# A change to a kernel

A Trainium2 kernel in raw Bass. Each change is traced through the code before it is run; then its result is given, and at the end why.

## The inputs

From the reference program:

~~~python
D_MODEL = 1024
BATCH = 1
SEQ = 256
DEPTH = 2
N_MIXERS = 2
N_POOL_LAYERS = (DEPTH + 1) // 2
N_ATTN_LAYERS = DEPTH // 2
POOL_WINDOWS = (2, 4, 8, 16)
N_POOL_GROUPS = len(POOL_WINDOWS)
POOL_GROUP_DIM = D_MODEL // N_POOL_GROUPS
HEAD_DIM = 64
N_Q_HEADS = D_MODEL // HEAD_DIM
N_KV_HEADS = 4
GQA_GROUP = N_Q_HEADS // N_KV_HEADS
WINDOW = 128
BLOCK = 128
ROPE_THETA = 500000.0
ROT_DIM = HEAD_DIM // 4
D_FF = 2816
LN_EPS = 1e-5
DEEPNORM_ALPHA = (2 * DEPTH) ** 0.25
DEEPNORM_BETA = (8 * DEPTH) ** -0.25
NEG_INF = -1e30
kernel_name = "hybrid_pool_swa_sink_macaron_deepnorm"
_drawn_inputs = setup_inputs
def setup_inputs(seed: int = 0) -> dict:
    key = jax.random.key(seed)
    ks = jax.random.split(key, 16)
    f32 = jnp.float32
    D, F = D_MODEL, D_FF
    QKV = (N_Q_HEADS + 2 * N_KV_HEADS) * HEAD_DIM
    x = jax.random.normal(ks[0], (BATCH, SEQ, D), f32)
    offs = jax.random.randint(ks[1], (BATCH, 1), 0, 1024, dtype=jnp.int32)
    positions = jnp.arange(SEQ, dtype=jnp.int32)[None, :] + offs
    ln_g = 1.0 + 0.02 * jax.random.normal(ks[2], (DEPTH, 3, D), f32)
    ln_b = 0.02 * jax.random.normal(ks[3], (DEPTH, 3, D), f32)
    ffn_w_gate = jax.random.normal(ks[4], (DEPTH, 2, D, F), f32) * D ** -0.5
    ffn_w_up = jax.random.normal(ks[5], (DEPTH, 2, D, F), f32) * D ** -0.5
    ffn_w_down = jax.random.normal(ks[6], (DEPTH, 2, F, D), f32) * (F ** -0.5 * DEEPNORM_BETA)
    pool_w = jax.random.normal(ks[7], (N_POOL_LAYERS, N_POOL_GROUPS, POOL_GROUP_DIM, POOL_GROUP_DIM), f32) * (POOL_GROUP_DIM ** -0.5 * DEEPNORM_BETA)
    pool_b = 0.01 * jax.random.normal(ks[8], (N_POOL_LAYERS, D), f32)
    pool_scale = 1.0 + 0.1 * jax.random.normal(ks[9], (N_POOL_LAYERS, D), f32)
    attn_w_qkv = jax.random.normal(ks[10], (N_ATTN_LAYERS, D, QKV), f32) * D ** -0.5
    attn_b_qkv = 0.01 * jax.random.normal(ks[11], (N_ATTN_LAYERS, QKV), f32)
    attn_sinks = 0.5 * jax.random.normal(ks[12], (N_ATTN_LAYERS, N_Q_HEADS), f32)
    attn_w_o = jax.random.normal(ks[13], (N_ATTN_LAYERS, N_Q_HEADS * HEAD_DIM, D), f32) * ((N_Q_HEADS * HEAD_DIM) ** -0.5 * DEEPNORM_BETA)
    attn_b_o = 0.01 * jax.random.normal(ks[14], (N_ATTN_LAYERS, D), f32)
    return {"x": x, "positions": positions, "ln_g": ln_g, "ln_b": ln_b,
            "ffn_w_gate": ffn_w_gate, "ffn_w_up": ffn_w_up, "ffn_w_down": ffn_w_down,
            "pool_w": pool_w, "pool_b": pool_b, "pool_scale": pool_scale,
            "attn_w_qkv": attn_w_qkv, "attn_b_qkv": attn_b_qkv, "attn_sinks": attn_sinks,
            "attn_w_o": attn_w_o, "attn_b_o": attn_b_o}
def setup_inputs(seed=0):
    import zlib
    import numpy as np
    out = dict(_drawn_inputs(seed))
    spreads = {}
    factors = {'pool_b': 8.0, 'attn_b_qkv': 8.0, 'attn_sinks': 8.0, 'attn_b_o': 8.0}
    for name, (base, spread) in spreads.items():
        noise = np.random.default_rng([zlib.crc32(name.encode()), seed]).standard_normal(out[name].shape)
        drawn = base * np.exp(spread * noise) if base else spread * noise
        out[name] = __import__('jax').numpy.asarray(drawn.astype(out[name].dtype))
    for name, factor in factors.items():
        out[name] = (out[name] * factor).astype(out[name].dtype)
    return out
~~~

## The kernel

This version passes the check below. Parts that the changes do not touch are left out, as marked.

~~~python
import math
from contextlib import ExitStack
import numpy as np
import concourse.bass as bass
from concourse import mybir
P = 128
D = 1024
S = 256
F = 2816
KT = D // P
TT = S // P
UNITS = F // P
# ... lines 13 to 20 left out
GC = D // len(WINDOWS)
ALPHA = 4.0 ** 0.25
EPS = 1e-5
# ... lines 24 to 27 left out
POOL_UNITS = 2
WO_UNITS = 8
RAW_UNITS = 2
# ... lines 31 to 33 left out
D_POOL = UNITS
D_WO = 3 * UNITS + POOL_UNITS
X0 = [-2, UNITS - 4, 2 * UNITS - 6, 3 * UNITS - 8 + QKV_UNITS]
X_QKV = 3 * (UNITS - RAW_UNITS)
G_SLOTS = 2
D_SLOTS = 4
T_EVENT = {1: 1, 2: 2, 3: 3, 4: 4}
FFN_NORM = [0, 2, 3, 5]
FFN_EVENT = [0, 1, 2, 4]
QKV_EVENT = 3
def trunk_kernel(nc, x, positions, ln_g, ln_b, w_gate, w_up, w_down, pool_w, pool_b, pool_scale,
# ... lines 45 to 51 left out
    with ExitStack() as ctx:
        def sb(name, shape, dt=f32):
            return ctx.enter_context(nc.sbuf_tensor(name, shape, dt))
        def sem(name):
            return ctx.enter_context(nc.semaphore(name))
        raw_g = sb("raw_g", [P, 2, 2, 2048])
        raw_d = sb("raw_d", [P, 2, 2, 1024])
        g_hi = sb("g_hi", [P, G_SLOTS, 2048], f32r)
        g_lo = sb("g_lo", [P, G_SLOTS, 2048], f32r)
# ... lines 61 to 64 left out
        hT_hi = sb("hT_hi", [P, D_SLOTS, S], f32r)
        hT_lo = sb("hT_lo", [P, D_SLOTS, S], f32r)
        xn = sb("xn", [P, TT, D])
        ax = sb("ax", [P, TT, D])
# ... lines 69 to 71 left out
        gb = sb("gb", [P, 2, D])
# ... lines 73 to 76 left out
        stats = sb("stats", [P, 2, 6])
        mv = sb("mv", [P, 2, 2])
        rstd = sb("rstd", [P, 2, 2])
# ... lines 80 to 93 left out
        pT = [gb[:, i, :].rearrange("p (b h q) -> p b h q", b=2, h=4) for i in range(2)]
        ps = ctx.enter_context(nc.psum_tensor("ps", [P, 8, 512], f32))
        ACC = [[ps[:, 2 * t + h, :] for h in range(2)] for t in range(TT)]
        WORK = 4
# ... lines 98 to 100 left out
        g_hi_done = sem("g_hi_done")
        g_lo_done = sem("g_lo_done")
# ... lines 103 to 105 left out
        g_used = sem("g_used")
        d_used = sem("d_used")
        silu_done = sem("silu_done")
        hf_done = sem("hf_done")
        h_hi_done = sem("h_hi_done")
# ... lines 111 to 117 stand in the diff
        xf_lo_done = sem("xf_lo_done")
        xf_up_done = sem("xf_up_done")
        x_hi_done = sem("x_hi_done")
        x_lo_done = sem("x_lo_done")
        ax_done = sem("ax_done")
# ... lines 123 to 125 left out
        res_step = sem("res_step")
# ... lines 127 to 140 left out
        order = sem("dve_order")
        qkv_done = sem("qkv_done")
# ... lines 143 to 160 left out
        TASKS = [(g, n) for g in range(NKV) for n in range(TT)]
# ... lines 162 to 164 left out
        def raw_unit(G, half):
            c = raw_g[:, (G // 2) % 2, half, :].rearrange("p (k f) -> p k f", k=KT)
            return c[:, :, (G % 2) * P:(G % 2 + 1) * P]
        def raw_qkv(G, half):
            return raw_g[:, (G // 2) % 2, G % 2, half * 1024:(half + 1) * 1024].rearrange("p (k f) -> p k f", k=KT)
        def g_half(buf, X, half):
            return buf[:, X % G_SLOTS, half * 1024:(half + 1) * 1024].rearrange("p (k f) -> p k f", k=KT)
        def split_unit(f, u):
            return (X_QKV + u, G_QKV + u, raw_qkv) if f is None else (X0[f] + u, G0[f] + u, raw_unit)
# ... lines 174 to 179 stand in the diff
            gate_v = w_gate.rearrange("l i (k p) f -> (l i) p k f", p=P)
            up_v = w_up.rearrange("l i (k p) f -> (l i) p k f", p=P)
            down_v = w_down.rearrange("l i (u p) d -> (l i) p u d", p=P)
            qkv_v = w_qkv[0].rearrange("(k p) c -> p k c", p=P)
            wo_v = w_o[0].rearrange("(u p) d -> p u d", p=P)
            pool_v = pool_w[0].rearrange("g (k p) d -> p k g d", p=P)
            def load_gate_up(f, c, it=0):
                C = G0[f] // 2 + c
                if c == 2:
                    sp.wait_ge(g_used, G0[f] + RAW_UNITS)
                elif c > 2:
                    sp.wait_ge(g_lo_done, 2 * (X0[f] + 2 * c - 2) + 8 * it)
                elif f > 0:
                    sp.wait_ge(g_lo_done, 2 * (X0[f] + 2 * c))
# ... lines 194 to 196 left out
            def load_down(f, c, it=0):
                E = D0[f] // 2 + c
                after(sp, d_lo_done, 2 * (E - 1) + 4 * it)
                for m in range(2):
                    sp.dma_start(raw_d[:, E % 2, m, :], down_v[f, :, bass.ds(2 * c + m + 4 * it, 1), :].rearrange("p a d -> p (a d)")).then_inc(d_in[E % 2], 16)
            def load_d(E, srcs):
                after(sp, d_lo_done, 2 * (E - 1))
                for m, src in enumerate(srcs):
                    dst = raw_d[:, E % 2, m, :]
                    sp.dma_start(dst.rearrange("p (g d) -> p g d", g=4) if len(src.shape) == 3 else dst, src).then_inc(d_in[E % 2], 16)
            first = raw_g[:, 0, :, :].rearrange("p m (k f) -> p m k f", k=KT)
            for t in range(TT):
                sp.dma_start(xn[:, t, :], x[0, t * P:(t + 1) * P, :]).then_inc(x_in[t], 16)
                for m, w in enumerate((gate_v, up_v)):
                    sp.dma_start(first[:, m, :, t * P:(t + 1) * P], w[0, :, :, t * P:(t + 1) * P]).then_inc(unit0_in[m] if t == 0 else g_in[0], 16)
# ... lines 212 to 243 left out
        def _(gp):
            for j in range(HALF):
                gp.memset(invf[:, j:j + 1], float(np.float32(THETA) ** np.float32(-2.0 * j / ROT)))
            gp.memset(mhalf[:, :], -0.5).then_inc(consts, 1)
            gp.memset(kT[:, :, :, :], 0.0).then_inc(kz_done, 1)
            gp.wait_ge(g_used, 4)
            gp.dma_start(band[:, :, :], bands.rearrange("g p c -> p g c")).then_inc(band_in, 16)
            gp.dma_start(aux[:, 0:D], pool_scale[0:1, :].to_broadcast([P, D])).then_inc(aux_in, 16)
            gp.dma_start(aux[:, D:2 * D], pool_b[0:1, :].to_broadcast([P, D])).then_inc(aux_in, 16)
            gp.wait_ge(aux_in, 32)
            gp.tensor_tensor(aux[:, D:2 * D], aux[:, D:2 * D], aux[:, 0:D], ALU.mult).then_inc(bs_done, 1)
            def residual_mult(n, t):
                gp.wait_ge(xn_done, 4 * n + 2 * t + 2)
                gp.tensor_tensor(ax[:, t, :], xn[:, t, :], gb[:, 0, :], ALU.mult).then_inc(res_step, 1)
            def residual_add(step, t):
                gp.wait_ge(res_step, step + 3 + t)
                gp.tensor_tensor(ax[:, t, :], ax[:, t, :], gb[:, 1, :], ALU.add).then_inc(ax_done, 1)
            for n in range(6):
                if n > 0:
                    gp.wait_ge(ax_done, 2 * n + 2)
                if n == 4:
                    gp.wait_ge(oT_ps, len(TASKS))
                gp.dma_start(gb[:, 0, :], ln_g[n // 3, n % 3:n % 3 + 1, :].to_broadcast([P, D])).then_inc(gb_in, 16)
                gp.dma_start(gb[:, 1, :], ln_b[n // 3, n % 3:n % 3 + 1, :].to_broadcast([P, D])).then_inc(gb_in, 16)
                if n == 0:
                    for k in range(POOL_UNITS):
                        raw = raw_d[:, (D_POOL // 2) % 2, k, :]
                        if k == 0:
                            gp.wait_ge(d_in[(D_POOL // 2) % 2], 32 * (D_POOL // 4 + 1))
                        gp.tensor_tensor(raw, raw, aux[:, 0:D], ALU.mult).then_inc(d_scaled, 1)
                    gp.wait_ge(bs_done, 1)
                step = {0: 0, 3: 4}.get(n)
                if step is not None:
                    gp.wait_ge(gb_in, 32 * (n + 1))
                    gp.tensor_scalar(gb[:, :, :], gb[:, :, :], ALPHA, None, ALU.mult).then_inc(res_step, 1)
                    gp.wait_ge(res_step, step + 1)
                    if n == 3:
# ... lines 281 to 299 stand in the diff
                if n == 1:
                    gp.dma_start(aux[:, 0:1536], b_qkv[0:1, :].to_broadcast([P, 1536])).then_inc(aux_in, 16)
                    gp.dma_start(aux[:, 1536:2560], b_o[0:1, :].to_broadcast([P, D])).then_inc(aux_in, 16)
        def attention_act(act, g_split, d_split):
            def wo_split(k):
                d_split(D_WO + k)
# ... lines 306 to 331 left out
            def pT_copy(i):
                if TASKS[i][1] == 0:
                    act.wait_ge(pT_ps, i + 1)
                    if i == 0:
                        act.wait_ge(ax_done, 10)
# ... lines 337 to 371 left out
        def _(act):
            def g_split(f, u, it=0):
                X, G, src = split_unit(f, u)
                act.wait_ge(g_in[(G // 2) % 2], 32 * (G // 4 + 1) + 32 * it)
                after(act, g_used, (G0[f] + u - 3 if f is not None and u < 4 else G - 1) + 4 * it)
                for half in range(2):
                    act.activation(g_half(g_hi, X, half), src(G, half), ACT.Copy).then_inc(g_hi_done, 1)
            def d_split(E, it=0):
                if E == 0:
                    act.wait_ge(unit0_in[2], 16)
                else:
                    act.wait_ge(d_in[(E // 2) % 2], 32 * (E // 4 + 1) + 32 * it)
                after(act, d_used, E - D_SLOTS + 1 + 4 * it)
                act.activation(d_hi[:, E % D_SLOTS, :], raw_d[:, (E // 2) % 2, E % 2, :], ACT.Copy).then_inc(d_hi_done, 1)
            def silu_of(f, u, it=0):
                act.wait_ge(g_used, G0[f] + u + 1 + 4 * it)
                act.activation(silu[:, u % 2, :], ps[:, WORK + u % 2, 0:S], ACT.Silu).then_inc(silu_done, 1)
            def h_hi_of(f, u, it=0):
# ... lines 390 to 400 stand in the diff
                if u + 1 < UNITS:
                    d_split(D0[f] + u + 1, it)
            def channel_major(e):
                for t in range(TT):
                    act.wait_ge(tr_done, 4 * e + 2 * t + 2)
                    bank = ps[:, WORK + 3, :].rearrange("p (k s) -> p k s", k=4)
                    if e == 0:
                        act.activation(xf[:, t, 4:8, :], bank, ACT.Copy).then_inc(xf_up_done, 4)
                    else:
# ... lines 410 to 418 stand in the diff
                for q, ready in enumerate((xf_lo_done, xf_up_done)):
                    act.wait_ge(ready, 8 * e + 4 * t + 4)
                    act.activation(xT_hi[:, 4 * q:4 * q + 4, t * P:(t + 1) * P], xf[:, t, 4 * q:4 * q + 4, :], ACT.Copy).then_inc(x_hi_done, 1)
            act.dma_start(cst[:, 0, :], masks[0]).then_inc(ident_in, 16)
            act.dma_start(lnrow[:, 0, :], ln_g.rearrange("l n (k p) -> (l n k) p", p=P)).then_inc(small_in, 16)
# ... lines 424 to 429 left out
            channel_major(0)
            for f in range(FFNS):
                d_split(D0[f])
# ... lines 433 to 438 left out
                with act.Fori(0, (UNITS - 6) // 4) as it:
                    for u in range(4, 8):
                        unit(f, u, it)
                for u in range(UNITS - 2, UNITS):
                    unit(f, u)
                if f == 0:
                    for k in range(POOL_UNITS):
                        act.wait_ge(d_scaled, k + 1)
                        d_split(D_POOL + k)
                    for c in range(KT // 2):
                        act.wait_ge(u_done, c + 1)
# ... lines 450 to 459 stand in the diff
                    channel_major(QKV_EVENT)
                    attention_act(act, g_split, d_split)
                    g_split(3, RAW_UNITS)
                    channel_major(4)
        def rotary_tables(dve, link):
# ... lines 465 to 467 left out
            for i in range(4):
                grid = 2.0 ** (9 + 11 * i)
                part = math.floor(turn * grid) / grid if i < 3 else float(np.float32(turn))
                parts.append(part)
                turn -= part
            A = [ang[:, i] for i in range(8)]
            magic = 1.5 * 2.0 ** 23
            link(dve.tensor_copy(ang[:, 7, :, 0], pos_i[:, :]))
            link(dve.tensor_tensor(A[0], ang[:, 7, :, 0:1].to_broadcast([P, TT, HALF]),
                                   invf[:, :].rearrange("p (a j) -> p a j", a=1).to_broadcast([P, TT, HALF]), ALU.mult))
# ... lines 478 to 491 left out
        def attention_dve(dve, link, note, g_split, d_split):
# ... lines 493 to 500 left out
            def chunk(c, t):
                dve.wait_ge(qkv_done, 2 * c + t + 1)
                src = ps[:, (2 * c + t) % 4, :]
# ... lines 504 to 518 left out
            def scores(i):
                g, n = TASKS[i]
                s = sc[i % 2]
                if n == 0:
                    dve.wait_ge(s_done, i + 1)
                    after(dve, pT_ps, i - 1)
                    ins = dve.tensor_tensor(s[:, :, :], ps[:, WORK, :].rearrange("p (h j) -> p h j", h=4),
# ... lines 526 to 536 left out
                dve.tensor_scalar(st[:, 1, :], st[:, 5, :], -1.0, None, ALU.mult).then_inc(m_done, 1)
            def probabilities(i):
# ... lines 539 to 542 left out
                dve.tensor_tensor(sc[i % 2][:, :, :], sc[i % 2][:, :, :], st[:, 0, :].rearrange("p (h a) -> p h a", a=1).to_broadcast([P, 4, P]), ALU.mult).then_inc(p_done, 1)
            def pT_masked(i):
                if TASKS[i][1] == 1:
                    dve.wait_ge(pT_ps, i + 1)
                    src = ps[:, WORK + 2, :].rearrange("p (h q) -> p h q", h=4)
                    dve.tensor_tensor(pT[i % 2][:, 1], src, cst[:, 3:4, :].to_broadcast([P, 4, P]), ALU.mult)
                    dve.tensor_tensor(pT[i % 2][:, 0], src, prevT[:, :, :].to_broadcast([P, 4, P]), ALU.mult).then_inc(pT_v, 1)
            def o_lo(i):
# ... lines 551 to 553 left out
                for e, rows in enumerate((slice(0, HD), slice(HD, P))):
                    last = dve.tensor_tensor(xT_lo[rows, 2 * g:2 * g + 2, n * P:(n + 1) * P], bank[rows, :, e, :],
                                             xT_hi[rows, 2 * g:2 * g + 2, n * P:(n + 1) * P].bitcast(f32), ALU.subtract)
                last.then_inc(oT_lo_done, 1)
            dve.wait_ge(sin_done, 1)
            link(dve.tensor_scalar(rot[:, :, 2, :], rot[:, :, 1, :], -1.0, None, ALU.mult))
            dve.wait_ge(aux_in, 64)
            dve.wait_ge(cst_in, 16)
            dve.wait_ge(x_lo_done, 4 * QKV_EVENT + 4)
            link(dve.tensor_scalar(prevT[:, 0, :], cst[:, 3, :], -1.0, 1.0, ALU.mult, ALU.add))
            chunk(0, 0)
            g_split(None, 2)
            chunk(0, 1)
            g_split(None, 3)
# ... lines 568 to 573 stand in the diff
            scores(0)
            for i in range(len(TASKS)):
                probabilities(i)
                if i >= 1:
                    o_lo(i - 1)
# ... lines 579 to 584 left out
                if i >= 2:
                    d_split(D_WO + i)
            o_lo(len(TASKS) - 1)
        @block.vector
        def _(dve):
            count = [0]
            def note(ins):
                count[0] += 1
                ins.then_inc(order, 1)
                return count[0]
            def link(ins):
                dve.wait_ge(order, note(ins))
            def g_split(f, u, it=0, halves=(0, 1)):
# ... lines 598 to 605 stand in the diff
                dve.tensor_tensor(d_lo[:, E % D_SLOTS, :], raw_d[:, (E // 2) % 2, E % 2, :], d_hi[:, E % D_SLOTS, :].bitcast(f32), ALU.subtract).then_inc(d_lo_done, 1)
            def h_of(f, u, it=0):
                dve.wait_ge(silu_done, UNITS * f + u + 1 + 4 * it)
                dve.tensor_tensor(hf[:, u % 2, :], silu[:, u % 2, :], ps[:, WORK + u % 2, S:2 * S], ALU.mult).then_inc(hf_done, 1)
            def h_lo_of(f, u, it=0):
                dve.wait_ge(h_hi_done, UNITS * f + u + 1 + 4 * it)
# ... lines 612 to 622 stand in the diff
                if u + 1 < UNITS:
                    d_split(D0[f] + u + 1, it)
                if f == 0 and u in (2, 3):
                    dve.tensor_scalar(ax[:, u - 2, :], xn[:, u - 2, :], ALPHA, None, ALU.mult).then_inc(ax_done, 1)
# ... lines 627 to 653 stand in the diff
                for h in range(2):
                    dve.scalar_tensor_tensor(xn[:, t, HALVES[h]], xn[:, t, HALVES[h]], mv[:, t, 0:1], gb[:, 0, HALVES[h]],
                                             ALU.subtract, ALU.mult).then_inc(xn_done, 1)
                dve.wait_ge(rstd_done, 2 * n + t + 1)
                for h in range(2):
                    dve.wait_ge(xn_done, 4 * n + 2 * t + h + 1)
                    dve.scalar_tensor_tensor(xn[:, t, HALVES[h]], xn[:, t, HALVES[h]], rstd[:, t, 1:2], gb[:, 1, HALVES[h]],
                                             ALU.mult, ALU.add).then_inc(y_done, 1)
            def channel_major(e, t):
                dve.wait_ge(tr_done, 4 * e + 2 * t + 1)
                bank = ps[:, WORK + 2, :].rearrange("p (k s) -> p k s", k=4)
                if e == 0:
                    dve.tensor_copy(xf[:, t, 0:4, :], bank).then_inc(xf_lo_done, 4)
                else:
                    for k in range(4):
                        dve.tensor_scalar(xf[:, t, k, :], bank[:, k, :], lnT[:, 0, e, k:k + 1], lnT[:, 1, e, k:k + 1], ALU.mult, ALU.add).then_inc(xf_lo_done, 1)
            def x_lo(e, t):
                for q in range(2):
                    dve.wait_ge(x_hi_done, 4 * e + 2 * t + q + 1)
                    at = slice(4 * q, 4 * q + 4), slice(t * P, (t + 1) * P)
                    dve.tensor_tensor(xT_lo[:, at[0], at[1]], xf[:, t, at[0], :], xT_hi[:, at[0], at[1]].bitcast(f32),
                                      ALU.subtract).then_inc(x_lo_done, 1)
            def residual(n, t):
                if t == 0:
                    dve.wait_ge(gb_in, 32 * (n + 1))
                dve.wait_ge(xn_done, 4 * n + 2 * t + 2)
                link(dve.scalar_tensor_tensor(ax[:, t, :], xn[:, t, :], ALPHA, gb[:, 0, :], ALU.mult, ALU.mult))
                dve.scalar_tensor_tensor(ax[:, t, :], gb[:, 1, :], ALPHA, ax[:, t, :], ALU.mult, ALU.add).then_inc(ax_done, 1)
            for t in range(TT):
                channel_major(0, t)
            for t in range(TT):
                x_lo(0, t)
            for f in range(FFNS):
                d_split(D0[f])
                for u in range(4):
# ... lines 689 to 692 left out
                    if f == 0 and u == 2:
                        rotary_tables(dve, link)
                with dve.Fori(0, (UNITS - 6) // 4) as it:
                    for u in range(4, 8):
                        unit(f, u, it)
# ... lines 698 to 736 stand in the diff
        def pool_pe(pe, three):
            pe.wait_ge(band_in, 16)
            pe.wait_ge(hf_done, UNITS)
            for t in range(TT):
                for c in range(KT // 2):
                    for k in (2 * c, 2 * c + 1):
                        b = band[:, k // 2, :]
                        o = ps[:, WORK + c, (k % 2) * S:(k % 2 + 1) * S]
                        if k % 4 == 0:
                            pe.wait_ge(xn_done, 2 * t + k // 4 + 1)
                        if t == 0:
                            last = pe.matmul(o, xn[:, 0, k * P:(k + 1) * P], b[:, 0:S], start=k % 2 == 0, stop=False)
                            if k == 0:
                                last.then_inc(d_used, 1)
                        else:
                            last = pe.matmul(o[:, P:S], xn[:, 1, k * P:(k + 1) * P], b[:, S:S + P], start=False, stop=k % 2 == 1)
                    if t == 1:
                        last.then_inc(u_done, 1)
            for t in range(TT):
                for g in range(len(WINDOWS)):
                    for j in range(2):
                        k, E = 2 * g + j, D_POOL + j
                        if t == 0:
                            pe.wait_ge(u_lo_done, g + 1)
                            if g == 0:
                                pe.wait_ge(d_lo_done, E + 1)
                        tok = slice(t * P, (t + 1) * P)
                        w_hi, w_lo = (b[:, E % D_SLOTS, g * GC:(g + 1) * GC] for b in (d_hi, d_lo))
                        last = three(ACC[t][g // 2][:, (g % 2) * GC:(g % 2 + 1) * GC], xT_hi[:, k, tok], xT_lo[:, k, tok],
# ... lines 766 to 772 stand in the diff
                X = X_QKV + 2 * c + half
                bank = ps[:, (2 * c + t) % 4, :]
                tok = slice(t * P, (t + 1) * P)
                if part != 1:
                    if c == 0:
                        pe.wait_ge(x_hi_done, 4 * e + 2 * t + half + 1)
                    if c == 2 and half == 0:
                        pe.wait_ge(qkv_sb, t + 1)
                    for j in range(4):
                        if t == 0 and j % 2 == 0:
                            pe.wait_ge(g_lo_done, 2 * X + j // 2 + 1)
                        w_hi, w_lo = (b[:, X % G_SLOTS, 512 * j:512 * (j + 1)] for b in (g_hi, g_lo))
                        k = 4 * half + j
                        ins = pe.matmul(bank, xT_hi[:, k, tok], w_hi, start=k == 0, stop=False)
                        if j == 0 and (used or d_counted):
                            ins.then_inc(d_used if d_counted else g_used, 1)
                        pe.matmul(bank, xT_hi[:, k, tok], w_lo, start=False, stop=False)
                if part != 0:
                    if c == 0:
                        pe.wait_ge(x_lo_done, 4 * e + 2 * t + half + 1)
                    for j in range(4):
                        k = 4 * half + j
                        last = pe.matmul(bank, xT_lo[:, k, tok], g_hi[:, X % G_SLOTS, 512 * j:512 * (j + 1)], start=False, stop=k == KT - 1)
                    return last
            def to_channels(c, t, used=False):
# ... lines 798 to 804 left out
                for j in range(4):
                    src = kd[:, t, j, :, :].rearrange("p e d -> p (e d)") if c == 0 else xn[:, t, 512 * (c - 1) + P * j:512 * (c - 1) + P * (j + 1)]
                    last = pe.transpose(ps[:, (2 if c == 2 else WORK + 2) + t, P * j:P * (j + 1)], src, ident)
                    if j == 0 and used:
                        last.then_inc(g_used, 1)
                last.then_inc(qkT_ps, 1)
            def scores(i):
# ... lines 812 to 817 left out
                for h in range(4):
# ... lines 819 to 821 left out
                    last = pe.matmul(o, qT[:, head // 2, n * P:(n + 1) * P], kT[:, g, head % 2, keys], start=True, stop=True)
                last.then_inc(s_done, 1)
            def probs_T(i):
# ... lines 825 to 827 left out
                for h in range(4):
                    last = pe.transpose(ps[:, WORK + 2, P * h:P * (h + 1)], sc[i % 2][:, h, :], ident)
                last.then_inc(pT_ps, 1)
            def values(i):
# ... lines 832 to 837 left out
                v = [vd[:, t, g, :, :].rearrange("p e d -> p (e d)") for t in range(TT)]
                if i == 0:
                    pe.wait_ge(qkT_done, 4)
                if n == 1:
                    ins = pe.matmul(o, v[0], prev, start=True, stop=False)
                    if i == 1:
                        ins.then_inc(g_used, 1)
                pe.matmul(o, v[n], own, start=n == 0, stop=True).then_inc(oT_ps, 1)
            def wo(k, ts=(0, 1)):
                if ts[0] == 0:
                    pe.wait_ge(oT_lo_done, 2 * (k // 2) + (2 if ts[-1] == 1 else 1))
                    if k == 0:
                        pe.wait_ge(qkT_done, 6)
                else:
# ... lines 852 to 864 stand in the diff
            to_channels(0, 0)
            qkv(1, 1, 1).then_inc(qkv_done, 1)
            to_channels(0, 1, used=True)
            to_channels(1, 0)
            qkv(2, 0, 0)
            scores(0)
            to_channels(1, 1)
            qkv(2, 0, 1).then_inc(g_used, 1)
            for i in range(len(TASKS)):
# ... lines 874 to 881 left out
                if i < 2:
                    qkv(2, 1, i).then_inc(qkv_done, 1)
# ... lines 884 to 893 left out
        def _(pe):
            ident = cst[:, 0, :]
            def three(out_, l_hi, l_lo, r_hi, r_lo, start, stop):
# ... lines 897 to 899 left out
            def gate_up_raw(f, u, t, ms=(0, 1)):
                e, G = FFN_EVENT[f], G0[f] + u
                if f > 0 and u == 0 and t == 0 or f == 0 and u == 1 and t == 0 and ms[0] == 0:
                    pe.wait_ge(g_in[(G // 2) % 2], 32 * (G // 4 + 1))
                for m in ms:
                    if f == 0 and u == 0 and t == 0:
                        pe.wait_ge(unit0_in[m], 16)
                    for i, k in enumerate((0, 4, 1, 5, 2, 6, 3, 7) if f > 0 else range(KT)):
                        if m == 0 and u == 0:
                            pe.wait_ge((xf_lo_done, xf_up_done)[k // 4], 8 * e + 4 * t + k % 4 + 1)
                        last = pe.matmul(ps[:, WORK + u % 2, m * S + t * P:m * S + (t + 1) * P], raw_unit(G, m)[:, k, :],
                                         xf[:, t, k, :], start=i == 0, stop=i == KT - 1)
                if t == TT - 1:
                    last.then_inc(g_used, 1)
            def gate_up(f, u, it=0):
                X = X0[f] + u
                pe.wait_ge(g_lo_done, 2 * X + 2 + 8 * it)
                pe.wait_ge(hf_done, UNITS * f + u - 1 + 4 * it)
                for m in range(2):
                    for k in range(KT):
                        if u == RAW_UNITS and m == 0 and k == 0:
                            pe.wait_ge(x_lo_done, 4 * FFN_EVENT[f] + 4)
                        w_hi, w_lo = g_half(g_hi, X, m)[:, k, :], g_half(g_lo, X, m)[:, k, :]
# ... lines 923 to 946 stand in the diff
                for q in range(2):
                    pe.wait_ge(*((xn_done, 4 * e + 2 * t + q + 1) if e > 0 else (x_in[t], 16)))
                    after(pe, (xf_lo_done, xf_up_done)[q], 8 * e + 4 * t)
                    for k in range(4 * q, 4 * q + 4):
                        last = pe.transpose(ps[:, WORK + 2 + q, (k % 4) * P:(k % 4 + 1) * P], xn[:, t, k * P:(k + 1) * P], ident)
                        if k == 0 and used:
                            last.then_inc(d_used, used)
                    last.then_inc(tr_done, 1)
            pe.wait_ge(ident_in, 16)
            for f in range(FFNS):
# ... lines 957 to 964 left out
                if f == 0:
                    pe.wait_ge(small_in, 64)
                    pe.wait_ge(xf_up_done, 8)
                    for a in range(2):
                        last = pe.transpose(ps[:, 7, 48 * a:48 * (a + 1)], lnrow[:, a, :], ident[0:48, 0:48])
                    last.then_inc(lnT_ps, 1)
                ffn_down(f, 0)
                with pe.Fori(0, (UNITS - 6) // 4) as it:
                    for u in range(2, 6):
                        gate_up(f, u, it)
                        ffn_down(f, u - 1, it=it)
                last_u = UNITS - 4
                gate_up(f, last_u)
                ffn_down(f, last_u - 1)
                gate_up(f, last_u + 1)
                ffn_down(f, last_u, (0,))
                gate_up(f, last_u + 2)
                ffn_down(f, last_u + 1, (0,))
                gate_up(f, last_u + 3)
# ... lines 984 to 997 stand in the diff
    full = np.zeros((4, S, S), np.float64)
    for g, win in enumerate(WINDOWS):
        for s in range(S):
            lo = max(s + 1 - win, 0)
            full[g, lo:s + 1, s] = 1.0 / (s + 1 - lo)
# ... lines 1003 to 1008 left out
def kernel(**inputs):
# ... lines 1010 to 1014 left out
    for name, a in named:
        a = np.ascontiguousarray(a)
        arrays[f"in_{name}"] = a
        args.append(nc.dram_tensor(f"in_{name}", a.shape, mybir.dt.from_np(a.dtype), kind="ExternalInput").ap())
    args.append(nc.dram_tensor("out_y", (1, S, D), mybir.dt.float32, kind="ExternalOutput").ap())
# ... lines 1020 to 1022 left out
~~~

## The check

Each version is built for the chip and then run in the instruction-level simulator with its race detector on. The run must end, and the outputs must be finite and agree with the reference within bounds. A version can fail by a data race, a semaphore race, a deadlock, NaN or inf, wrong values, a read of memory that it has not written, or a refusal by the build. The simulator fills memory that was never written with NaN and refuses most reads of bytes that still belong to an earlier tile.

## Change 1, to the kernel above

~~~diff
--- before.py
+++ after.py
@@ -111,7 +111,6 @@
         h_lo_done = sem("h_lo_done")
         acc_done = sem("acc_done")
         stat_done = sem("stat_done")
-        var_done = sem("var_done")
         rstd_done = sem("rstd_done")
         xn_done = sem("xn_done")
         tr_done = sem("tr_done")
@@ -174,6 +173,14 @@
         two_banks = ps[:, WORK:WORK + 2, :].rearrange("p b (h j) -> p (b h) j", h=2)
         rtmp = xf[:, 1, 0:2, :].rearrange("p a (h j) -> p a h j", h=8)
         prevT = xf[:, 1, 2:3, :]
+        def next_split(f, u, it):
+            if 1 <= u < UNITS - 2:
+                return f, u + 2, it
+            if f == 2 and u == UNITS - 2:
+                return None, 0
+            if f < 2 and u == UNITS - 1:
+                return f + 1, RAW_UNITS
+            return None
         block = ctx.enter_context(nc.Block())
         @block.sync
         def _(sp):
@@ -281,19 +288,15 @@
                         gp.wait_ge(aux_in, 64)
                     gp.tensor_tensor(gb[:, 1, :], gb[:, 1, :], aux[:, D:2 * D] if n == 0 else aux[:, 1536:2560], ALU.add).then_inc(res_step, 1)
                     gp.wait_ge(res_step, step + 2)
-                if n == 3:
-                    X, G, src = split_unit(None, 1)
-                    gp.wait_ge(g_hi_done, 2 * X + 1)
-                    gp.wait_ge(g_lo_done, 2 * X)
-                    gp.tensor_tensor(g_half(g_lo, X, 0), src(G, 0), g_half(g_hi, X, 0).bitcast(f32), ALU.subtract).then_inc(g_lo_done, 1)
                 for t in range(TT):
                     gp.wait_ge(stat_done, 2 * n + t + 1)
-                    gp.tensor_scalar(rstd[:, t, 0:1], mv[:, t, 1:2], EPS, None, ALU.add).then_inc(var_done, 1)
-                    gp.wait_ge(var_done, 2 * n + t + 1)
                     gp.tensor_tensor(rstd[:, t, 1:2], rstd[:, t, 0:1], mhalf[:, :], ALU.pow).then_inc(rstd_done, 1)
                     if step is not None and t == 0:
                         residual_mult(n, 0)
-                if step is not None:
+                        if n == 3:
+                            residual_add(step, 0)
+                if n == 0:
+                    gp.wait_ge(xn_done, 4)
                     residual_add(step, 0)
                     residual_mult(n, 1)
                     residual_add(step, 1)
@@ -390,11 +393,12 @@
                 act.wait_ge(hf_done, UNITS * f + u + 1 + 4 * it)
                 act.activation(hT_hi[:, (D0[f] + u) % D_SLOTS, :], hf[:, u % 2, :], ACT.Copy).then_inc(h_hi_done, 1)
             def unit(f, u, it=0):
+                ahead = next_split(f, u, it)
+                if ahead and u == UNITS - 1:
+                    g_split(*ahead)
                 silu_of(f, u, it)
-                if 1 <= u < UNITS - 2:
-                    g_split(f, u + 2, it)
-                elif f == 2 and u == UNITS - 2:
-                    g_split(None, 0)
+                if ahead and u < UNITS - 1:
+                    g_split(*ahead)
                 h_hi_of(f, u, it)
                 if f == 0 and u == 0:
                     g_split(0, RAW_UNITS)
@@ -410,9 +414,9 @@
                         for k in range(4, 8):
                             act.activation(xf[:, t, k, :], bank[:, k - 4, :], ACT.Identity, bias=lnT[:, 1, e, k:k + 1],
                                            scale=lnT[:, 0, e, k:k + 1]).then_inc(xf_up_done, 1)
-                    if e == QKV_EVENT:
+                    if e > 0:
                         x_hi(e, t)
-                if e != QKV_EVENT:
+                if e == 0:
                     for t in range(TT):
                         x_hi(e, t)
             def x_hi(e, t):
@@ -450,10 +454,8 @@
                         for k in (2 * c, 2 * c + 1):
                             last = act.activation(xT_hi[:, k, :], ps[:, WORK + c, (k % 2) * S:(k % 2 + 1) * S], ACT.Copy, scale=lnT[:, 0, 0, k:k + 1])
                         last.then_inc(u_hi_done, 1)
-                    g_split(1, RAW_UNITS)
                     channel_major(1)
                 if f == 1:
-                    g_split(2, RAW_UNITS)
                     channel_major(2)
                 if f == 2:
                     g_split(None, 1)
@@ -568,6 +570,10 @@
             d_split(D_WO)
             d_split(D_WO + 1)
             g_split(None, 4)
+            dve.wait_ge(res_step, 6)
+            dve.wait_ge(ax_done, 9)
+            link(dve.tensor_tensor(ax[:, 1, :], xn[:, 1, :], gb[:, 0, :], ALU.mult))
+            dve.tensor_tensor(ax[:, 1, :], ax[:, 1, :], gb[:, 1, :], ALU.add).then_inc(ax_done, 1)
             chunk(1, 0)
             chunk(1, 1)
             g_split(None, 5)
@@ -598,8 +604,6 @@
                 X, G, src = split_unit(f, u)
                 for half in halves:
                     dve.wait_ge(g_hi_done, 2 * X + half + 1 + 8 * it)
-                    if halves == (1,):
-                        dve.wait_ge(g_lo_done, 2 * X + 1)
                     dve.tensor_tensor(g_half(g_lo, X, half), src(G, half), g_half(g_hi, X, half).bitcast(f32), ALU.subtract).then_inc(g_lo_done, 1)
             def d_split(E, it=0):
                 dve.wait_ge(d_hi_done, E + 1 + 4 * it)
@@ -612,11 +616,12 @@
                 slot = (D0[f] + u) % D_SLOTS
                 dve.tensor_tensor(hT_lo[:, slot, :], hf[:, u % 2, :], hT_hi[:, slot, :].bitcast(f32), ALU.subtract).then_inc(h_lo_done, 1)
             def unit(f, u, it=0):
+                ahead = next_split(f, u, it)
+                if ahead and u == UNITS - 1:
+                    g_split(*ahead)
                 h_of(f, u, it)
-                if 1 <= u < UNITS - 2:
-                    g_split(f, u + 2, it)
-                elif f == 2 and u == UNITS - 2:
-                    g_split(None, 0)
+                if ahead and u < UNITS - 1:
+                    g_split(*ahead)
                 h_lo_of(f, u, it)
                 if f == 0 and u == 0:
                     g_split(0, RAW_UNITS)
@@ -627,27 +632,48 @@
                 elif u in (2, 3):
                     residual(FFN_EVENT[f], u - 2)
             HALVES = [slice(512 * h, 512 * (h + 1)) for h in range(2)]
-            def statistics(n, t, coef, early=None):
-                for h in range(2):
-                    dve.wait_ge(acc_done, 4 * n + 2 * t + h + 1)
-                    link(dve.scalar_tensor_tensor(xn[:, t, HALVES[h]], ACC[t][h], coef, ax[:, t, HALVES[h]], ALU.mult, ALU.add))
-                    last = dve.bn_stats(stats[:, h, :], xn[:, t, HALVES[h]])
-                    if h == 0:
-                        note(last)
-                        if early:
-                            early()
-                link(last)
-                dve.bn_aggr(mv[:, t, :], stats[:, :, :].rearrange("p a b -> p (a b)")).then_inc(stat_done, 1)
-            def normalise(n, t, coef, filler=None, early=None):
-                statistics(n, t, coef, early)
-                if filler:
-                    filler(t)
+            def residual_sum(n, t, h, coef):
+                dve.wait_ge(acc_done, 4 * n + 2 * t + h + 1)
+                return note(dve.scalar_tensor_tensor(xn[:, t, HALVES[h]], ACC[t][h], coef, ax[:, t, HALVES[h]], ALU.mult, ALU.add))
+            def half_statistics(t, h, summed):
+                dve.wait_ge(order, summed)
+                return note(dve.bn_stats(stats[:, h, :], xn[:, t, HALVES[h]]))
+            def variance(t, counted):
+                dve.wait_ge(order, counted)
+                link(dve.bn_aggr(mv[:, t, :], stats[:, :, :].rearrange("p a b -> p (a b)")))
+                dve.tensor_scalar(rstd[:, t, 0:1], mv[:, t, 1:2], EPS, None, ALU.add).then_inc(stat_done, 1)
+            def normalise(n, t):
                 dve.wait_ge(rstd_done, 2 * n + t + 1)
                 for h in range(2):
                     dve.tensor_scalar(xn[:, t, HALVES[h]], xn[:, t, HALVES[h]], mv[:, t, 0:1], rstd[:, t, 1:2],
                                       ALU.subtract, ALU.mult).then_inc(xn_done, 1)
+            def layer_norm(n, coef, e=None, ready=None, behind_first=None, early_lo=False):
+                if ready:
+                    ready(0)
+                half_statistics(0, 0, residual_sum(n, 0, 0, coef))
+                variance(0, half_statistics(0, 1, residual_sum(n, 0, 1, coef)))
+                if ready:
+                    ready(1)
+                first = residual_sum(n, 1, 0, coef)
+                normalise(n, 0)
+                if e is not None:
+                    channel_major(e, 0)
+                if behind_first:
+                    behind_first()
+                half_statistics(1, 0, first)
+                variance(1, half_statistics(1, 1, residual_sum(n, 1, 1, coef)))
+                if early_lo:
+                    x_lo(e, 0)
+                normalise(n, 1)
+                if e is not None:
+                    channel_major(e, 1)
+                    for t in range(1 if early_lo else 0, TT):
+                        x_lo(e, t)
             def normalise_out(n, t, coef):
-                statistics(n, t, coef)
+                sums = [residual_sum(n, t, 0, coef)]
+                half_statistics(t, 0, sums[0])
+                sums.append(residual_sum(n, t, 1, coef))
+                variance(t, half_statistics(t, 1, sums[1]))
                 if t == 0:
                     dve.wait_ge(gb_in, 32 * (n + 1))
                 dve.wait_ge(stat_done, 2 * n + t + 1)
@@ -698,39 +724,24 @@
                 for u in range(UNITS - 2, UNITS):
                     unit(f, u)
                 if f == 0:
-                    for t in range(TT):
-                        normalise(0, t, 0.5, filler=lambda t: d_split(D_POOL + t))
+                    layer_norm(0, 0.5)
+                    for j in range(POOL_UNITS):
+                        d_split(D_POOL + j)
                     for c in range(KT // 2):
                         dve.wait_ge(u_hi_done, c + 1)
                         for k in (2 * c, 2 * c + 1):
                             last = dve.scalar_tensor_tensor(xT_lo[:, k, :], ps[:, WORK + c, (k % 2) * S:(k % 2 + 1) * S], lnT[:, 0, 0, k:k + 1],
                                                             xT_hi[:, k, :].bitcast(f32), ALU.mult, ALU.subtract)
                         last.then_inc(u_lo_done, 1)
-                    for t in range(TT):
-                        dve.wait_ge(ax_done, 2 + t + 1)
-                        normalise(1, t, 1.0, filler=lambda t: g_split(1, RAW_UNITS, halves=(t,)))
-                        channel_major(1, t)
-                    for t in range(TT):
-                        x_lo(1, t)
+                    layer_norm(1, 1.0, 1, ready=lambda t: dve.wait_ge(ax_done, 2 + t + 1))
                 elif f == 1:
-                    for t in range(TT):
-                        normalise(2, t, 0.5, filler=lambda t: g_split(2, RAW_UNITS, halves=(t,)))
-                        channel_major(2, t)
-                    for t in range(TT):
-                        x_lo(2, t)
+                    layer_norm(2, 0.5, 2)
                 elif f == 2:
-                    normalise(3, 0, 0.5, filler=lambda t: g_split(None, 1, halves=(1,)))
-                    channel_major(QKV_EVENT, 0)
-                    normalise(3, 1, 0.5, early=lambda: x_lo(QKV_EVENT, 0))
-                    channel_major(QKV_EVENT, 1)
-                    x_lo(QKV_EVENT, 1)
+                    g_split(None, 1, halves=(0,))
+                    layer_norm(3, 0.5, QKV_EVENT, behind_first=lambda: g_split(None, 1, halves=(1,)), early_lo=True)
                     attention_dve(dve, link, note, g_split, d_split)
-                    for t in range(TT):
-                        dve.wait_ge(ax_done, 8 + t + 1)
-                        normalise(4, t, 1.0, filler=lambda t: g_split(3, RAW_UNITS, halves=(t,)))
-                        channel_major(4, t)
-                    for t in range(TT):
-                        x_lo(4, t)
+                    layer_norm(4, 1.0, 4, ready=lambda t: dve.wait_ge(ax_done, 8 + t + 1))
+                    g_split(3, RAW_UNITS)
                 else:
                     for t in range(TT):
                         normalise_out(5, t, 0.5)
@@ -766,7 +777,7 @@
                                      w_hi, w_lo, j == 0, j == 1)
                     if g % 2 == 1:
                         last.then_inc(acc_done, 1)
-        def attention_pe(pe, three, down, transposes, rest_of_ffn):
+        def attention_pe(pe, three, down, transposes):
             ident = cst[:, 0, :]
             e = QKV_EVENT
             def qkv(c, half, t, used=False, part=None, d_counted=False):
@@ -852,13 +863,15 @@
                     pe.wait_ge(oT_lo_done, 2 * (k // 2) + 2)
                 down(D_WO + k, xT_hi[:, k, :], xT_lo[:, k, :], ts, k == 0, k == WO_UNITS - 1)
             transposes(e, 0)
-            rest_of_ffn()
-            qkv(0, 0, 0, d_counted=True)
+            qkv(0, 0, 0, part=0, d_counted=True)
             qkv(0, 1, 0, part=0)
+            qkv(0, 0, 0, part=1)
+            qkv(0, 1, 0, part=1).then_inc(qkv_done, 1)
             transposes(e, 1)
-            qkv(0, 1, 0, part=1).then_inc(qkv_done, 1)
-            qkv(0, 0, 1).then_inc(g_used, 1)
-            qkv(0, 1, 1).then_inc(qkv_done, 1)
+            qkv(0, 0, 1, part=0)
+            qkv(0, 1, 1, part=0)
+            qkv(0, 0, 1, part=1).then_inc(g_used, 1)
+            qkv(0, 1, 1, part=1).then_inc(qkv_done, 1)
             qkv(1, 0, 0, used=True)
             qkv(1, 0, 1).then_inc(g_used, 1)
             qkv(1, 1, 0).then_inc(qkv_done, 1)
@@ -923,24 +936,24 @@
                         last = three(ps[:, WORK + u % 2, m * S:(m + 1) * S], w_hi, w_lo,
                                      xT_hi[:, k, :], xT_lo[:, k, :], k == 0, k == KT - 1)
                 last.then_inc(g_used, 1)
-            def down(E, l_hi, l_lo, ts, first, final, it=0):
+            def down(E, l_hi, l_lo, ts, first, final, it=0, hs=(0, 1)):
                 if ts[0] == 0:
                     pe.wait_ge(d_lo_done, E + 1 + 4 * it)
                 for t in ts:
-                    for h in range(2):
+                    for h in hs:
                         w_hi, w_lo = (b[:, E % D_SLOTS, 512 * h:512 * (h + 1)] for b in (d_hi, d_lo))
                         tok = slice(t * P, (t + 1) * P)
                         last = three(ACC[t][h], l_hi[:, tok], l_lo[:, tok], w_hi, w_lo, first, final)
                         if final:
                             last.then_inc(acc_done, 1)
-                if not final and ts[-1] == TT - 1:
+                if not final and ts[-1] == TT - 1 and hs[-1] == 1:
                     last.then_inc(d_used, 1)
-            def ffn_down(f, u, ts=(0, 1), it=0):
+            def ffn_down(f, u, ts=(0, 1), it=0, hs=(0, 1)):
                 if ts[0] == 0:
                     pe.wait_ge(h_lo_done, UNITS * f + u + 1 + 4 * it)
                 E = D0[f] + u
                 final = u == UNITS - 1
-                down(E, hT_hi[:, E % D_SLOTS, :], hT_lo[:, E % D_SLOTS, :], ts, u == 0, final, it)
+                down(E, hT_hi[:, E % D_SLOTS, :], hT_lo[:, E % D_SLOTS, :], ts, u == 0, final, it, hs)
             def transposes(e, t, used=0):
                 if e == 1:
                     pe.wait_ge(lnT_done, 1)
@@ -984,14 +997,13 @@
                 ffn_down(f, last_u + 2, (0,))
                 ffn_down(f, last_u, (1,))
                 ffn_down(f, last_u + 3, (0,))
-                ffn_down(f, last_u + 1, (1,))
-                ffn_down(f, last_u + 2, (1,))
-                if f != 2:
-                    ffn_down(f, last_u + 3, (1,))
+                for h in range(2):
+                    for u in range(last_u + 1, UNITS):
+                        ffn_down(f, u, (1,), hs=(h,))
                 if f == 0:
                     pool_pe(pe, three)
                 if f == 2:
-                    attention_pe(pe, three, down, transposes, lambda: ffn_down(2, UNITS - 1, (1,)))
+                    attention_pe(pe, three, down, transposes)
 _INS = ["x", "positions", "ln_g", "ln_b", "ffn_w_gate", "ffn_w_up", "ffn_w_down", "pool_w", "pool_b", "pool_scale",
         "attn_w_qkv", "attn_b_qkv", "attn_sinks", "attn_w_o", "attn_b_o"]
 def pool_bands():
~~~

### Trace

1. The hunks in order.
 - `var_done` goes.
 - `next_split` is new and returns (f, u, it) for the g slots.
 - GpSimd: the n==3 half split of `g_lo` and the EPS add go. `residual_add(4, 0)` moves behind `residual_mult(3, 0)`. n==0 waits `xn_done` 4.
 - ACT `unit`: at u=21 the next layer's split comes first. `channel_major` runs `x_hi` per t for e>0. Two `g_split` calls go.
 - DVE attention: the residual for `ax[:, 1]` is added.
 - DVE `g_split` loses a `g_lo_done` wait. `unit` matches ACT. The norm becomes `layer_norm`.
 - PE: qkv parts are reordered, `down` gains `hs`, the tail downs go by half, and `rest_of_ffn` goes.

2. Does `next_split` keep the earlier schedule? UNITS=22. u=0 gives None, u=1..19 give u+2, and f=2, u=20 gives (None, 0). The Fori has (22-6)//4 = 4 trips of u=4..7; the last, u=7 with it=3, is unit 19 and splits unit 21. Only f=0 and f=1 at u=21 are new, returning (f+1, 2).

3. The moved split, f=0, u=21: X = X0[1]+2 = 18+2 = 20, slot 0. ACT waits `g_used` G0[1]+2-3 = 21, taking G0[1]=22. Slot 0 was last read by X=18, unit 20, whose `g_used` increment is number 21. Unit 21 uses X=19, slot 1. DVE writes `g_lo` only after `g_hi_done` 41, which ACT raises behind that wait, so the WAR on `g_lo` is covered too.

4. Can the moved split starve? It needs pair C=12 loaded. `sp.wait_ge(g_lo_done, 2 * (X0[f] + 2 * c))` is 40, every f=0 split, and unit 21's was done in unit 19. The pool load waits `d_lo_done` 20, and `load_down(1, 0)`, E=12, waits 22, reached in unit 20. Only a `load_down(1, 1)`, E=13, waits 24, which needs the pool splits after norm 0. SP's sequence is left out, so whether that load precedes `load_gate_up(1, 1)` cannot be read. No printed line makes a cycle.

5. GpSimd counts. n=0 takes `res_step` to 1, 2 (gb), 3, 4 (mults). n=3 gives 5, 6, then 7 from `residual_mult(3, 0)`; `residual_add(4, 0)` waits 4+3+0=7. `ax_done` was 8 and becomes 9. At n=0, the wait on `xn_done` 4 needs `normalise(0, 1)`, which needs `rstd_done` 2. That increment is in the t loop before the wait, so no cycle arises.

6. EPS now runs on DVE: `link(dve.bn_aggr(...))`, then the add of `mv[:, t, 1:2]` into `rstd[:, t, 0:1]` raises `stat_done`. GpSimd's pow waits `stat_done` and reads that byte range. The next write of `rstd[:, t, 0:1]` follows DVE's wait on the preceding norm's `rstd_done`. All printed users of `var_done` are removed.

7. The added DVE residual. `res_step` 6 means gb is scaled and biased. `xn[:, 1]` comes from `normalise(3, 1)`: `x_lo(3, 1)` with q=1 waits `x_hi_done` 16, behind `tr_done` 16, behind `xn_done` 16. The multiply is linked before the add reads `ax[:, 1]`. The wait on `ax_done` 9 orders the two producers of that semaphore, so value 9 can only be GpSimd's. The same wait covers GpSimd's reads of `xn[:, 0]` before chunk 1.

8. `pT` aliases `gb`. ACT's first `pT_copy` waits `ax_done` 10, after DVE's last gb read. DVE's `pT_masked` comes after GpSimd's gb reads, covered by 9, and after its own, covered by its wait on `ax_done` 10 in `chunk(1, 1)`. GpSimd reloads gb at n=4 behind `ax_done` 10 and `oT_ps` 8.

9. `layer_norm` hazards. `residual_sum` returns its order count and `half_statistics` waits for it. `variance` waits for the second bn_stats count, which includes the first. `stats` is shared between t values: t=1's bn_stats follows t=0's linked bn_aggr. `residual_sum(n, 1, 0)` writes `xn[:, 1]` before t=0 is normalised. For n=1 and 4, `ready(1)` waits `ax_done` 4 and 10 first, so the earlier readers of `xn[:, 1]` and the writers of ax are done. `normalise_out` follows the same counts.

10. Is there a cycle from waiting acc_done 4n+3 before `normalise(n, 0)`? For FFN norms PE now issues every t=1 down before `transposes(e, 0)`; `rest_of_ffn`, which would have closed a cycle at n=3, is gone. For n=1 the pool's t=1 matmuls end `pool_pe`. For n=4 the tail of `wo` is left out; nothing printed puts `transposes(4, 0)` ahead of it.

11. The tail downs. u=18 for t=1 keeps both halves. Then h=0 runs u=19, 20, 21 and h=1 the same. `acc_done` rises 1, 2 for t=0, then 3 for bank 2 and 4 for bank 3, matching 4n+2t+h+1. `d_used` fires only with hs[-1]==1 and not final: once each for 19 and 20, in order. Pool `d_split(23)` waits 20, which is u=19's last read. While DVE reads bank 2, PE writes bank 3: different banks.

12. The qkv parts. Bank 0 starts at k=0 in part 0 and stops at k=7 in part 1 of half 1; all partials fall between. Bank 0 was read as ACC[0][0] before `xn_done`, hence before `x_hi_done` 13. Part 1 for t=0 waits `x_lo_done` 13 and 14. DVE raises those in the early `x_lo(3, 0)`, ahead of `normalise(3, 1)` and without needing `transposes(e, 1)`. `.then_inc(g_used, 1)` and the `qkv_done` increments hang on part=1 calls, which return `last`; part=0 returns None and is not chained. The slot of X_QKV is last read by `qkv(0, 0, 1, part=1)`, where it is released.

13. QKV unit 1's split is now wholly DVE's: half 0 waits `g_hi_done` 2X+1, half 1 2X+2. ACT's `g_split(None, 1)` precedes its `channel_major(3)` and waits a `g_used` that PE raises in the last gate_up. One engine now increments `g_lo_done`, so the removed wait is replaced by FIFO order.

14. Per-t `x_hi`: `x_hi(1, 0)` writes columns 0..127 while pool t=1 matmuls may have been reading columns 128..255. The t=0 readers ended at `acc_done`, ahead of `tr_done`. For e=4, `wo` slices tokens the same way. ACT waits `xf_lo_done` 8e+4, and DVE's `channel_major(e, 0)` does not need ACT's t=1 work.

15. Weighing. No printed line yields a fault. The riskiest new access is DVE's write of `ax[:, 1]` with gb and xn shared by GpSimd and attention; `dve.wait_ge(ax_done, 9)` and ACT's wait of 10 close it. What remains is a deadlock in the unseen SP order or the `wo` tail. A pass is forecast.

Verdict before the run: it passes the check (chance of passing: 82 in 100).

### Result

The version passed the check. It also gave the right result on a Trainium2 chip.

## Why change 1 passed

A near version deadlocked:

~~~text
DeadlockException: Deadlock detected!
simulate(): machine quiescent with 36 timeline(s) still parked — deadlock:
  core 0 I-1008: parked on SemWait { wait: SyncWait { sync_type: semaphore, id: 122, ant_name: Some("tr_done"), wait_mode: sem_ge_imm, wait_value: Some(16), wait_reg: None }, receive_overhead_ns: 8 }
  core 0 I-1984: parked on SemWait { wait: SyncWait { sync_type: semaphore, id: 122, ant_name: Some("tr_done"), wait_mode: sem_ge_imm, wait_value: Some(15), wait_reg: None }, receive_overhead_ns: 7 }
[cut]
~~~

From that version to this one:

~~~diff
--- before.py
+++ after.py
@@ -648,5 +648,5 @@
                     dve.tensor_scalar(xn[:, t, HALVES[h]], xn[:, t, HALVES[h]], mv[:, t, 0:1], rstd[:, t, 1:2],
                                       ALU.subtract, ALU.mult).then_inc(xn_done, 1)
-            def layer_norm(n, coef, e=None, ready=None, filler=None):
+            def layer_norm(n, coef, e=None, ready=None, behind_first=None, early_lo=False):
                 if ready:
                     ready(0)
@@ -659,12 +659,14 @@
                 if e is not None:
                     channel_major(e, 0)
+                if behind_first:
+                    behind_first()
                 half_statistics(1, 0, first)
                 variance(1, half_statistics(1, 1, residual_sum(n, 1, 1, coef)))
-                if filler:
-                    filler()
+                if early_lo:
+                    x_lo(e, 0)
                 normalise(n, 1)
                 if e is not None:
                     channel_major(e, 1)
-                    for t in range(TT):
+                    for t in range(1 if early_lo else 0, TT):
                         x_lo(e, t)
             def normalise_out(n, t, coef):
@@ -737,5 +739,5 @@
                 elif f == 2:
                     g_split(None, 1, halves=(0,))
-                    layer_norm(3, 0.5, QKV_EVENT, filler=lambda: g_split(None, 1, halves=(1,)))
+                    layer_norm(3, 0.5, QKV_EVENT, behind_first=lambda: g_split(None, 1, halves=(1,)), early_lo=True)
                     attention_dve(dve, link, note, g_split, d_split)
                     layer_norm(4, 1.0, 4, ready=lambda t: dve.wait_ge(ax_done, 8 + t + 1))
~~~

The likeliest break is the new PE order for event 3. PE runs `qkv(0, 0, 0, part=1)`, which waits `x_lo_done` 13, and then the half 1 part, which waits 14, both ahead of `transposes(e, 1)`.

DVE must therefore finish `x_lo(3, 0)` before it waits for token tile 1. The lines `if early_lo:` and `x_lo(e, 0)` do that: they stand before `normalise(n, 1)` and `channel_major(e, 1)`, and `layer_norm(3, ...)` passes `early_lo=True`. ACT supplies `x_hi_done` 13 and 14 in its own t=0 pass, after `tr_done` 14.

The near version ran `x_lo` for both tiles only after `channel_major(e, 1)`. Its message shows waits on `tr_done` 15 and 16. By the printed formulas, 15 is DVE's `4 * e + 2 * t + 1` and 16 is ACT's `4 * e + 2 * t + 2`, both at e=3, t=1. PE raises 15 and 16 in `transposes(3, 1)`, and was likely parked on `x_lo_done` 13; the printed part does not show that wait.

The rule comes from the code: each engine's printed program is in order, so a wait must not need an increment that stands behind it in a cycle.

The trace in hindsight. The forecast was right. Step 12 decided it: the early `x_lo(3, 0)` comes "without needing transposes(e, 1)", exactly what the near version lacked.

Step 9 is false in "`ready(1)` waits `ax_done` 4 and 10 first, so the earlier readers of `xn[:, 1]`" are done. `ax_done` orders no PE reads: `pool_pe` and `to_channels` read `xn[:, 1]` too. `residual_sum`'s own wait, `acc_done` 7 at n=1 and 19 at n=4, covers them, being raised by later PE matmuls.

Step 14's overlap of `x_hi(1, 0)` with the pool's t=1 matmuls cannot occur. ACT waits `tr_done` 6 from `transposes(1, 0)`, whose `xn_done` wait needs `acc_done` 7 from inside the pool's t=1 loop, so PE issues those transposes only after `pool_pe` ends. The step's conclusion stands.

Steps 3, 4, 10 and 13 rested partly on left-out lines: `G0`, the SP order, the `wo` tail and `G_QKV`. The simulator pass settles the doubts of steps 4 and 10 about a deadlock there.

To carry over. When matmuls that need one tile's low parts are moved ahead of the next tile's transposes, check that the engine producing those low parts issues them before its own wait on those transposes.
